# A change to a kernel

A Trainium2 kernel in raw Bass. Each change is traced through the code before it is run; then its result is given, and at the end why.

## The inputs

From the reference program:

~~~python
D_MODEL = 1024
BATCH = 1
SEQ = 256
DEPTH = 2
DEC_BATCH = 1
DEC_SEQ = 64
PAST_LEN = 256
CHUNK = 64
MLA_HEADS = 8
Q_RANK = 256
KV_RANK = 256
NOPE_DIM = 64
ROPE_DIM = 32
V_DIM = 64
ROPE_THETA = 10000.0
Q_BLOCK = 128
ATTN_SCALE = (NOPE_DIM + ROPE_DIM) ** -0.5
MLSTM_HEADS = 4
MLSTM_DH = 128
MLSTM_WIDTH = MLSTM_HEADS * MLSTM_DH
GMLP_GROUPS = 4
GMLP_DG = 128
GMLP_WIDTH = GMLP_GROUPS * GMLP_DG
GMLP_CHUNK = 128
BRANCH_WIDTH = 512
N_BRANCH = 3
N_EXPERTS = 16
N_GROUPS = 4
EXPERTS_PER_GROUP = N_EXPERTS // N_GROUPS
TOP_K = 2
D_EXPERT = 256
D_SHARED = 256
DN_ALPHA = (2 * DEPTH) ** 0.25
DN_BETA = (8 * DEPTH) ** -0.25
EPS = 1e-5
IN_SIZES = (Q_RANK, KV_RANK, ROPE_DIM, MLSTM_WIDTH, MLSTM_WIDTH, MLSTM_WIDTH,
            MLSTM_HEADS, MLSTM_HEADS, MLSTM_WIDTH, GMLP_WIDTH, GMLP_WIDTH, N_BRANCH * D_MODEL)
D_IN = sum(IN_SIZES)
FGATE_OFF = sum(IN_SIZES[:7])
kernel_name = 'streaming_hybrid_mla_mlstm_gmlp_moe'
~~~

The reference program's inputs, by name, type and shape:

~~~text
x_prompt: float32 [1, 256, 1024]
x_sample: float32 [1, 64, 1024]
cache_mla_ckv: float32 [2, 1, 256, 256]
cache_mla_krope: float32 [2, 1, 256, 32]
state_mlstm_c: float32 [2, 1, 4, 128, 128]
state_mlstm_n: float32 [2, 1, 4, 128]
state_mlstm_m: float32 [2, 1, 4]
w_in: float32 [2, 1024, 6696]
b_in: float32 [2, 6696]
q_norm_g: float32 [2, 256]
kv_norm_g: float32 [2, 256]
w_uq: float32 [2, 256, 768]
w_ukv: float32 [2, 256, 1024]
gmlp_ln_g: float32 [2, 512]
gmlp_ln_b: float32 [2, 512]
gmlp_ws: float32 [2, 4, 128, 128]
gmlp_bs: float32 [2, 4, 128]
w_branch: float32 [2, 3, 512, 1024]
w_out: float32 [2, 1024, 1024]
ln1_g: float32 [2, 1024]
ln1_b: float32 [2, 1024]
router_w: float32 [1024, 16]
router_b: float32 [16]
moe_w_gate: float32 [2, 16, 1024, 256]
moe_w_up: float32 [2, 16, 1024, 256]
moe_w_down: float32 [2, 16, 256, 1024]
shared_w_gate: float32 [2, 1024, 256]
shared_w_up: float32 [2, 1024, 256]
shared_w_down: float32 [2, 256, 1024]
ln2_g: float32 [2, 1024]
ln2_b: float32 [2, 1024]
~~~

## The kernel

This version passes the check below. Parts that the changes do not touch are left out, as marked.

~~~python
from contextlib import ExitStack
import concourse.bass as bass
import numpy as np
from concourse import mybir
F32, F16 = mybir.dt.float32, mybir.dt.float16
ALU = mybir.AluOpType
ACT = mybir.ActivationFunctionType
AXX = mybir.AxisListType.X
P = 128
DM, L = 1024, 2
TP, TS, PAST = 256, 64, 256
T = TP + TS
KD = DM // P
# ... lines 14 to 26 left out
WS = 64.0
XS = 4.0
UN = 1.0 / (WS * XS)
# ... lines 30 to 39 left out
SLOTS = 4
LEAD = 3
RAW = 8
BLK = 8 * P
# ... lines 44 to 51 left out
NB = D1 + EXPERTS + 1
assert D1 + EXPERTS + 1 == NB
def slot(l, n):
    return (l * NB + n) % SLOTS
# ... lines 56 to 60 left out
    def __init__(self, ctx, nc, name, per, before=0):
        self.sem, self.per, self.before = ctx.enter_context(nc.semaphore(name)), per, before
    def value(self, layer, n):
        return layer * self.per + (n + self.before)
def build_trunk(nc, d):
    with ExitStack() as ctx:
        def sb(name, shape, dt=F32):
            return ctx.enter_context(nc.sbuf_tensor(name, shape, dt))
        def sig(name, per, before=0):
            return Signal(ctx, nc, name, per, before)
        w32 = sb("w32", [P, RAW, BLK])
        whi = sb("whi", [P, SLOTS, BLK], F16)
        wlo = sb("wlo", [P, SLOTS, BLK], F16)
        xT = sb("xT", [P, KD * T])
        xhi = sb("xhi", [P, KD, T], F16)
# ... lines 76 to 189 left out
        place = sb("place", [P, 3, GROUPS])
        most = sb("most", [P, 1])
        most_i = sb("most_i", [P, 1], mybir.dt.int32)
        ht, h1, h2 = mq, mk, mo
        h_grp = br_hi[:, :].bitcast(F32)[:, 0:2 * PER_GROUP * CAP]
        bank = [ctx.enter_context(nc.psum_tensor(f"bank{i}", [P, 512], F32)) for i in range(8)]
        loaded = [sig(f"loaded{s}", 0) for s in range(RAW)]
        consts_in = sig("consts_in", 0)
        tables_in = sig("tables_in", 0)
# ... lines 199 to 204 stand in the diff
        consts_set = sig("consts_set", 0)
        ws_masked = sig("ws_masked", 1)
        layer_in = sig("layer_in", 16 * 5)
        rows_fr = sig("rows_fr", 16)
        hi_done = sig("hi_done", NB)
        lo_done = sig("lo_done", NB)
        blk_done = sig("blk_done", NB)
        x_hi = sig("x_hi", 2 * KD, KD)
        x_split = sig("x_split", 2 * KD, KD)
# ... lines 214 to 352 left out
                    return qk_ev.sem, qk_ev.value(l, 6 * hf + n - 1)
                return v_ev.sem, v_ev.value(l, 3 * hf + n - 7)
            if i < 13:
                return z_ev.sem, z_ev.value(l, i + 23)
            return z_ev.sem, z_ev.value(l, i + 12)
        block = ctx.enter_context(nc.Block())
        @block.sync
        def _(sp):
            H = KD // 2 * T
# ... lines 362 to 371 stand in the diff
                              (mats16[:, :, :], "mats16")):
                sp.dma_start(dst, d[name]).then_inc(consts_in.sem, 16)
            def front_load():
                for dst, name in ((mmask[:, :], "mmask"), (cosT[:, :], "cos"), (sinT[:, :], "sin")):
                    sp.dma_start(dst, d[name]).then_inc(tables_in.sem, 16)
                sp.dma_start(rows[:, :], d["rows"][0:1, :].broadcast_to([P, 4 * GW])).then_inc(rows_fr.sem, 16)
            def head_load():
                for dst, src in ((cache, d["cache"][0:P, :]), (kr[:, 0:PAST], d["krope"][0:ROPE, :]),
# ... lines 380 to 435 left out
            for n in range(SLOTS, L * NB):
                if n >= RAW:
                    sp.wait_ge(lo_done.sem, n - RAW + 1)
                load(n)
# ... lines 440 to 455 left out
            for c in range(2, KD + 1, 2):
                sp.wait_ge(x_hi.sem, x_hi.value(L, c - KD))
                sp.dma_start(d["y"][:, (c - 2) * T:c * T], xT[:, (c - 2) * T:c * T]
# ... lines 459 to 462 left out
        def _(pool):
# ... lines 464 to 472 left out
            for l in range(L):
                for k in range(2):
                    pool.wait_ge(ln_mean_sb.sem, ln_mean_sb.value(l, k + 1))
                    for c in range(OWN, KD):
                        nc.gpsimd.tensor_tensor(acc[:, c * T:(c + 1) * T], acc[:, c * T:(c + 1) * T],
                                                mu[:, 0, :], ALU.subtract).then_inc(ln_c.sem, 1)
        N_SET = 6
        @block.scalar
        def _(act):
            A = nc.scalar.activation
            def hi_at(l, n):
                n += l * NB
                if n < L * NB:
                    act.wait_ge(loaded[n % RAW].sem, 16 * (n // RAW + 1))
                    if n >= SLOTS:
                        act.wait_ge(blk_done.sem, n + 1 - SLOTS)
                    A(whi[:, n % SLOTS, :], w32[:, n % RAW, :], ACT.Copy, scale=WS
                      ).then_inc(hi_done.sem, 1)
            def ln_scalar(l, k, bias):
# ... lines 492 to 498 left out
                for c in range(KD):
                    act.wait_ge(ln_t.sem, ln_t.value(l, KD * k + c + 1))
                    if l == L - 1 and k == 1:
                        A(xT[:, c * T:(c + 1) * T], xT[:, c * T:(c + 1) * T], ACT.Identity,
                          bias=par_c[:, bias + c:bias + c + 1]).then_inc(x_hi.sem, 1)
                    else:
                        A(xhi[:, c, :], xT[:, c * T:(c + 1) * T], ACT.Identity,
                          bias=par_x[:, bias + c:bias + c + 1]).then_inc(x_hi.sem, 1)
            def square(l, k, c):
                act.wait_ge(y_done.sem, y_done.value(l, KD * k + c + 1))
# ... lines 509 to 521 stand in the diff
            for l in range(0, L):
                def hi_lead(g):
                    hi_at(l, g + LEAD)
                act.preload_act_table_set(LN_EXP)
                act.wait_ge(x_split.sem, x_split.value(l, 0))
                layer_par = par[:, bass.ds(l * NPAR, NPAR)]
                if l:
                    A(par_p[:, :], par_a[:, C_L2B:C_L2B + KD], ACT.Copy).then_inc(prev_set.sem, 1)
                    act.wait_ge(prev_set.sem, prev_set.value(l - 1, 1))
# ... lines 531 to 533 left out
                A(par_x[:, :], layer_par, ACT.Copy, scale=XS).then_inc(pars.sem, 1)
                act.wait_ge(pars.sem, pars.value(l, 1))
                for g in range(5):
                    hi_lead(g + 1)
                    if g == 2:
                        A(x_tail[:, :, 0:TS], xhi[:, :, TP:T], ACT.Copy)
# ... lines 540 to 584 left out
                def latents_hi():
                        act.wait_ge(layer_in.sem, layer_in.value(l, 80))
                        A(kv_hi[:, :, 0:PAST], cache.rearrange("p (k t) -> p k t", k=2), ACT.Copy,
                          scale=XS).then_inc(c_hi.sem, 1)
# ... lines 589 to 602 left out
                for h in range(0, MH):
# ... lines 604 to 608 left out
                    def hi_m(step):
                        hi_at(l, g0 + (step + LEAD))
# ... lines 611 to 647 left out
                    A(br_hi[:, bass.ds((h + 4) * T, T)], hout[:, :], ACT.Copy, scale=XS / 2
                      ).then_inc(bc_hi.sem, 1)
                    act.wait_ge(g_done.sem, g_done.value(l, h + 1))
                    A(br_hi[:, bass.ds((h + 8) * T, T)], gout[:, :], ACT.Copy, scale=XS
# ... lines 652 to 654 left out
                def hi_a(a):
                    hi_at(l, A0 + a + LEAD)
# ... lines 657 to 672 left out
                def v_out_hi(hf):
                    if hf:
                        act.wait_ge(stored.sem, stored.value(l, 16 * 4))
                    for n in range(3):
                        act.wait_ge(*item_done(l, hf, 8 + n))
                        b = item_bank(ITEM0[hf] + 8 + n)
                        for i in (2 * n, 2 * n + 1) if n < 2 else (4,):
                            m = P if i < 4 else TS
                            a = A(v_hl[0:m, hf, i, :, 0, :], b[0:m, (i % 2) * 2 * P:(i % 2 + 1) * 2 * P].rearrange(
                                "p (c n) -> p c n", c=4), ACT.Copy, scale=UN * XS)
# ... lines 683 to 757 left out
                for k in range(0, 3):
                    for j in range(4):
                        hi_at(l, k * 4 + (B0 + j + LEAD))
                for c in range(KD):
                    act.wait_ge(m_used.sem, m_used.value(l, 17 + c))
                    A(mhi[:, c, :], acc[:, c * T:(c + 1) * T], ACT.Copy, scale=UN * XS / 2
# ... lines 764 to 767 left out
                A(rw_hi[:, :, :], rw[:, :, :], ACT.Copy, scale=WS).then_inc(rw_h.sem, 1)
                for c in range(KD):
                    act.wait_ge(m_lo.sem, m_lo.value(l, c + 1))
                    if l:
                        a = A(acc[:, c * T:(c + 1) * T], xT[:, c * T:(c + 1) * T], ACT.Identity,
                              scale=ALPHA / XS, bias=par_p[:, c:c + 1])
                    else:
                        a = A(acc[:, c * T:(c + 1) * T], xT[:, c * T:(c + 1) * T], ACT.Copy, scale=ALPHA)
# ... lines 776 to 798 left out
                def shared_hi(f):
                    act.wait_ge(u_prod.sem, u_prod.value(l, f + 1))
                    A(hhi[:, f * T:(f + 1) * T], h2[:, :], ACT.Copy, scale=UN * UN * XS / 2
# ... lines 802 to 807 left out
                def acc_start(c):
                    a = A(acc[:, c * T:(c + 1) * T], xT[:, c * T:(c + 1) * T], ACT.Identity,
                          scale=ALPHA / XS, bias=par_a[:, C_L1B + c:C_L1B + c + 1])
# ... lines 811 to 816 left out
                def expert_hi(e, W, h0):
                    g0 = e * 4 + (U0 + 4)
                    for f in range(2):
                        hi_at(l, g0 + (2 * f + LEAD))
                        hi_at(l, g0 + (2 * f + 1 + LEAD))
# ... lines 822 to 827 left out
                        A(hhi[:, bass.ds((e * 2 + f) * W + h0, W)], h2[:, 0:W], ACT.Copy,
                          scale=UN * UN * XS / (2 * GS)).then_inc(u_hi.sem, 1)
                fits = act.value_load(most_i[0:1, 0:1]) < CAP + 1
                with act.If(fits):
# ... lines 832 to 849 left out
                    def products_hi(g):
                        act.wait_ge(e_prod.sem, e_prod.value(l, PER_GROUP * (g + 1)))
                        A(hhi[:, H0 + g * GW2:H0 + (g + 1) * GW2], h_grp, ACT.Copy, scale=UN * XS / GS
                          ).then_inc(e_hi.sem, 1)
                    for gg in range(0, GROUPS // 2):
                        for g2 in range(2):
                            act.wait_ge(ot_ps.sem, ot_ps.value(l, gg * 2 + (g2 + 1)))
                            A(slot_tok[0:CAP, bass.ds((gg * 2 + g2) * T, T)], bank[7][0:CAP, 0:T], ACT.Copy,
                              scale=1 / (UN * XS)).then_inc(ot_ev.sem, 1)
                            for qq in range(0, 2):
                                for e2 in range(2):
                                    e = gg * 8 + qq * 2 + (4 * g2 + e2)
                                    g0 = e * 4 + (U0 + 4)
                                    def hi_e(j):
                                        hi_at(l, g0 + (j + LEAD))
# ... lines 865 to 884 left out
                    def group_out(g, g2, hf):
                        act.wait_ge(blk_done.sem, blk_done.value(l, g * 4 + ((D0, D1)[hf] + 5)))
                        A(y_hi[0:CAP, bass.ds(g * 512, 512)], bank[(4, 2)[hf] + g2][0:CAP, :], ACT.Copy,
                          scale=UN * XS).then_inc(yg_hi.sem, 1)
                    for gg in range(0, GROUPS // 2):
                        for g2 in range(2):
                            for j in range(4):
                                n = D0 + 4 + 4 * g2 + j
                                hi_at(l, gg * 8 + n)
                            group_out(gg * 2 + g2, g2, 0)
                    hi_at(l, D1 + 3)
                    for c in range(4):
                        square(l, 1, c)
                    for g in range(GROUPS):
                        for j in range(4):
                            hi_at(l, D1 + 4 + 4 * g + j)
# ... lines 901 to 905 left out
                    hi_at(l, NB + LEAD)
                    act.sem_inc(u_tanh.sem, 2 * EXPERTS)
                    act.sem_inc(u_hi.sem, 2 * EXPERTS)
                with act.Else():
# ... lines 910 to 929 left out
                    for i in range(0, 4):
                        for j in range(4):
                            hi_at(l, i * 4 + (D0 + 1 + j + LEAD))
# ... lines 933 to 935 left out
                    for i in range(0, 3):
                        for j in range(4):
                            hi_at(l, i * 4 + (D1 + 1 + j + LEAD))
                    for j in range(4):
                        hi_lead(D1 + 13 + j)
                    hi_at(l, NB + LEAD)
# ... lines 942 to 946 left out
        def _(dve):
            V = nc.vector
            def lo_at(l, n):
                n += l * NB
                if n < L * NB:
                    dve.wait_ge(hi_done.sem, n + 1)
                    V.scalar_tensor_tensor(wlo[:, n % SLOTS, :], w32[:, n % RAW, :], WS,
                                           whi[:, n % SLOTS, :], ALU.mult, ALU.subtract
                                           ).then_inc(lo_done.sem, 1)
            def ln_vector(l, k, gain, bias):
                last = l == L - 1 and k == 1
                par_g = par_c if last else par_x
                def scaled(c):
                    if c >= OWN:
                        dve.wait_ge(ln_c.sem, ln_c.value(l, (KD - OWN) * k + c - OWN + 1))
                    V.scalar_tensor_tensor(xT[:, c * T:(c + 1) * T], acc[:, c * T:(c + 1) * T],
                                           par_g[:, gain + c:gain + c + 1], ln_r, ALU.mult, ALU.mult
                                           ).then_inc(ln_t.sem, 1)
                def split(c):
                    dve.wait_ge(x_hi.sem, x_hi.value(l, KD * k + c + 1))
                    V.scalar_tensor_tensor(xlo[:, c, :], xT[:, c * T:(c + 1) * T],
                                           par_x[:, bias + c:bias + c + 1], xhi[:, c, :],
                                           ALU.add, ALU.subtract).then_inc(x_split.sem, 1)
                dve.wait_ge(ln_musq.sem, ln_musq.value(l, k + 1))
                dve.wait_ge(ln_ps.sem, ln_ps.value(l, k + 1))
                V.tensor_tensor(bank[SQ_BANK[k]][:, 0:T], bank[SQ_BANK[k]][:, 0:T], mu[:, 1, :], ALU.subtract)
# ... lines 973 to 975 left out
                for c in range(OWN):
                    V.tensor_tensor(acc[:, c * T:(c + 1) * T], acc[:, c * T:(c + 1) * T], mu[:, 0, :], ALU.subtract)
# ... lines 978 to 1002 left out
                    add_square(l, k, c)
                if k == 1 and c == KD - 2:
                    add_square(l, k, 4)
                if k == 1 and c == KD - 1:
                    add_square(l, k, 5)
                    add_square(l, k, 6)
            def add_square(l, k, c):
                dve.wait_ge(y_sq.sem, y_sq.value(l, KD * k + c + 1))
# ... lines 1011 to 1022 stand in the diff
                def lo_lead(g):
                    n = g + LEAD
                    lo_at(l, n)
                lo_lead(1)
                dve.wait_ge(z_ev.sem, z_ev.value(l, 1))
                V.tensor_copy(r_f[:, 0, :], zf[32:32 + MH, 0, :])
                dve.drain()
                V.scalar_tensor_tensor(r_f[:, 1, :], r_f[:, 0, :], -1.0, r_f[:, 0, :], ALU.mult, ALU.max
                                       ).then_inc(f_abs.sem, 1)
# ... lines 1032 to 1038 left out
                V.scalar_tensor_tensor(r_f[:, 0, :], r_f[:, 0, :], 0.0, r_f[:, 3, :], ALU.min,
                                       ALU.subtract)
# ... lines 1041 to 1043 left out
                V.tensor_tensor(r_a, zf[0:MH, 0, :], r_b, ALU.subtract)
# ... lines 1045 to 1065 left out
                V.tensor_tensor(r_x[:, 2, :], r_x[:, 0, :], r_b, ALU.subtract)
# ... lines 1067 to 1114 left out
                def latents_lo():
                        dve.wait_ge(c_hi.sem, c_hi.value(l, 1))
                        V.scalar_tensor_tensor(kv_lo[:, :, 0:PAST], cache.rearrange("p (k t) -> p k t", k=2),
                                               XS, kv_hi[:, :, 0:PAST], ALU.mult, ALU.subtract
# ... lines 1119 to 1123 left out
                        V.scalar_tensor_tensor(cq_lo[:, 0, :], znorm[:, 0, :], par_x[:, C_QG:C_QG + 1],
                                               cq_hi[:, 0, :], ALU.mult, ALU.subtract)
                        V.scalar_tensor_tensor(cq_lo[:, 1, :], znorm[:, 1, :], par_x[:, C_QG + 1:C_QG + 2],
                                               cq_hi[:, 1, :], ALU.mult, ALU.subtract).then_inc(c_lo.sem, 1)
                        dve.wait_ge(c_hi.sem, c_hi.value(l, 3))
                        V.scalar_tensor_tensor(kv_lo[:, 0, PAST:KEYS], znorm[:, 2, :],
                                               par_x[:, C_KVG:C_KVG + 1], kv_hi[:, 0, PAST:KEYS], ALU.mult,
                                               ALU.subtract)
                        V.scalar_tensor_tensor(kv_lo[:, 1, PAST:KEYS], znorm[:, 3, :],
                                               par_x[:, C_KVG + 1:C_KVG + 2], kv_hi[:, 1, PAST:KEYS], ALU.mult,
                                               ALU.subtract).then_inc(c_lo.sem, 1)
                for h in range(0, MH):
                    g0 = h * MPER + M0
                    def lo_m(step):
                        lo_at(l, g0 + (step + LEAD))
# ... lines 1139 to 1194 left out
                    for i, (t0, n) in enumerate(TILES):
                        V.scalar_tensor_tensor(vg[0:n, i, :], gvt[0:n, i, bass.ds(h * P, P)],
                                               stat[0:n, i, 0:1], rows[0:n, bass.ds(h * P + 2 * GW, P)],
                                               ALU.subtract, ALU.mult)
# ... lines 1199 to 1230 left out
                    V.scalar_tensor_tensor(br_lo[:, bass.ds((h + 4) * T, T)], hout[:, :], XS / 2,
                                           br_hi[:, bass.ds((h + 4) * T, T)], ALU.mult, ALU.subtract
                                           ).then_inc(bc_lo.sem, 1)
                    dve.wait_ge(bc_hi.sem, bc_hi.value(l, h * 2 + 2))
                    V.scalar_tensor_tensor(br_lo[:, bass.ds((h + 8) * T, T)], gout[:, :], XS,
                                           br_hi[:, bass.ds((h + 8) * T, T)], ALU.mult, ALU.subtract
                                           ).then_inc(bc_lo.sem, 1)
                def lo_a(a):
                    lo_at(l, A0 + a + LEAD)
# ... lines 1240 to 1251 left out
                def v_out_lo(hf):
                    if hf:
                        dve.wait_ge(c_stored.sem, c_stored.value(l, 32 * MH))
                    for n in range(3):
                        dve.wait_ge(v_hi.sem, v_hi.value(l, 3 * hf + n + 1))
                        b = item_bank(ITEM0[hf] + 8 + n)
                        for i in (2 * n, 2 * n + 1) if n < 2 else (4,):
                            m = P if i < 4 else TS
                            a = V.scalar_tensor_tensor(
                                v_hl[0:m, hf, i, :, 1, :], b[0:m, (i % 2) * 2 * P:(i % 2 + 1) * 2 * P].rearrange(
                                    "p (c n) -> p c n", c=4), UN * XS, v_hl[0:m, hf, i, :, 0, :],
                                ALU.mult, ALU.subtract)
                        a.then_inc(v_ev.sem, 1)
                def columns_lo(u):
                    dve.wait_ge(t_hi.sem, t_hi.value(l, u + 1))
                    if u % 3 < 2:
                        V.scalar_tensor_tensor(prob_t[:, u % 2, 1, :], bank[6][:, 0:3 * P], PS,
                                               prob_t[:, u % 2, 0, :], ALU.mult, ALU.subtract
                                               ).then_inc(t_lo.sem, 1)
                    else:
                        V.scalar_tensor_tensor(prob_t[:, u % 2, 1, 0:2 * P], bank[6][:, 0:2 * P], PS,
                                               prob_t[:, u % 2, 0, 0:2 * P], ALU.mult, ALU.subtract)
                        V.scalar_tensor_tensor(prob_t[0:TS, u % 2, 1, 2 * P:3 * P], bank[6][0:TS, 2 * P:3 * P],
                                               PS, prob_t[0:TS, u % 2, 0, 2 * P:3 * P], ALU.mult, ALU.subtract
# ... lines 1276 to 1285 left out
                def out_lo(p):
                    dve.wait_ge(o_hi.sem, o_hi.value(l, p + 1))
                    V.scalar_tensor_tensor(br_lo[:, p * T:(p + 1) * T], half_sum[:, :], 1 / PS,
                                           br_hi[:, p * T:(p + 1) * T], ALU.mult, ALU.subtract
# ... lines 1290 to 1359 left out
                for c in range(KD):
                    dve.wait_ge(m_hi.sem, m_hi.value(l, c + 1))
                    V.scalar_tensor_tensor(mlo[:, c, :], acc[:, c * T:(c + 1) * T], UN * XS / 2,
                                           mhi[:, c, :], ALU.mult, ALU.subtract).then_inc(m_lo.sem, 1)
# ... lines 1364 to 1367 left out
                V.scalar_tensor_tensor(rw_lo[:, :, :], rw[:, :, :], WS, rw_hi[:, :, :], ALU.mult,
                                       ALU.subtract).then_inc(rw_l.sem, 1)
# ... lines 1370 to 1471 left out
                def hidden_lo(n, W, c0, gate):
                    dve.wait_ge(u_hi.sem, u_hi.value(l, n + 1))
                    scale = UN * UN * XS / (2 if gate is None else 2 * GS)
                    V.scalar_tensor_tensor(hlo[:, bass.ds(c0, W)], h2[:, 0:W], scale,
                                           hhi[:, bass.ds(c0, W)], ALU.mult, ALU.subtract
# ... lines 1477 to 1480 left out
                V.scalar_tensor_tensor(gt_lo[:, :, :], rt[:, 7], GS, gt_hi[:, :, :], ALU.mult,
                                       ALU.subtract).then_inc(gt_l.sem, 1)
# ... lines 1483 to 1488 left out
                def expert_lo(e, W):
                    g0 = e * 4 + (U0 + 4)
                    for f in range(2):
                        lo_at(l, g0 + (2 * f + LEAD))
                        lo_at(l, g0 + (2 * f + 1 + LEAD))
# ... lines 1494 to 1501 left out
                with dve.If(fits):
# ... lines 1503 to 1506 left out
                    V.tensor_tensor(gate_lo[0:EXPERTS, :], bank[4][0:EXPERTS, 0:GROUPS * CAP], gate_hi[0:EXPERTS, :],
                                    ALU.subtract).then_inc(g_lo.sem, 1)
                    W2 = 2 * CAP
                    def products_lo(g):
                        dve.wait_ge(e_hi.sem, e_hi.value(l, g + 1))
                        V.scalar_tensor_tensor(hlo[:, H0 + g * GW2:H0 + (g + 1) * GW2], h_grp, UN * XS / GS,
                                               hhi[:, H0 + g * GW2:H0 + (g + 1) * GW2], ALU.mult,
                                               ALU.subtract).then_inc(e_lo.sem, 1)
                    def two(ap):
                        return ap.rearrange("p (f n) -> p f n", f=2)
                    for ee in range(0, EXPERTS // 2):
                        for e2 in range(2):
                            e = ee * 2 + e2
                            g0 = e * 4 + (U0 + 4)
                            def lo_e(j):
                                lo_at(l, g0 + (j + LEAD))
# ... lines 1523 to 1545 left out
                    def group_out(g, g2, hf):
                        dve.wait_ge(yg_hi.sem, yg_hi.value(l, g + (4 * hf + 1)))
                        V.scalar_tensor_tensor(y_lo[0:CAP, bass.ds(g * 512, 512)],
                                               bank[(4, 2)[hf] + g2][0:CAP, :], UN * XS,
                                               y_hi[0:CAP, bass.ds(g * 512, 512)], ALU.mult, ALU.subtract
                                               ).then_inc(yg_lo.sem, 1)
                    for gg in range(0, GROUPS // 2):
                        for g2 in range(2):
                            for j in range(4):
                                n = D0 + 4 + 4 * g2 + j
                                lo_at(l, gg * 8 + n)
                            group_out(gg * 2 + g2, g2, 0)
                    lo_at(l, D1 + 3)
                    half_out(0)
                    for g in range(GROUPS):
                        for j in range(4):
                            lo_at(l, D1 + 4 + 4 * g + j)
# ... lines 1563 to 1567 left out
                    lo_at(l, NB + LEAD)
                with dve.Else():
# ... lines 1570 to 1574 left out
                    V.tensor_tensor(gate_lo[0:EXPERTS, 0:T], gate32[:, :], gate_hi[0:EXPERTS, 0:T],
                                    ALU.subtract).then_inc(g_lo.sem, 1)
# ... lines 1577 to 1579 left out
                    for i in range(0, 4):
                        for j in range(4):
                            lo_at(l, i * 4 + (D0 + 1 + j + LEAD))
# ... lines 1583 to 1585 left out
                    for i in range(0, 3):
                        for j in range(4):
                            lo_at(l, i * 4 + (D1 + 1 + j + LEAD))
# ... lines 1589 to 1592 left out
                    lo_at(l, NB + LEAD)
                    ln_vector(l, 1, C_L2G, C_L2B)
        @block.tensor
        def _(pe):
            M = nc.tensor.matmul
            TR = nc.tensor.transpose
            def group(out, subs, s, rhs):
                n = 0
                for k, sub in enumerate(subs):
                    for w, part in ((whi, 0), (whi, 1), (wlo, 0)):
                        ins = M(out, w[:, s, sub * P:(sub + 1) * P], rhs(part, k), start=(n == 0),
# ... lines 1604 to 1606 left out
            def x_rhs(part, k):
                return (xlo if part else xhi)[:, k, :]
            def ready(l, n):
                pe.wait_ge(lo_done.sem, lo_done.value(l, n + 1))
            def z_block(l, n, s, b):
                ready(l, n)
                group(bank[b][:, 0:T], range(8), s, x_rhs).then_inc(blk_done.sem, 1)
            def tok_block(l, n, s, b):
                ready(l, n)
                pe.wait_ge(tail_set.sem, tail_set.value(l, 1))
                for i, (t0, m) in enumerate(TILES[0:2]):
                    j = 0
                    for k in range(KD):
                        for x, w in ((xhi, whi), (xhi, wlo), (xlo, whi)):
                            M(bank[b][0:m, i * P:(i + 1) * P], x[:, k, t0:t0 + m],
                              w[:, s, k * P:(k + 1) * P], start=(j == 0), stop=(j == 3 * KD - 1))
                            j += 1
                for k in range(KD):
                    for w in (whi, wlo):
                        ins = M(bank[b][:, 2 * P:3 * P], x_tail[:, k, :], w[:, s, k * P:(k + 1) * P],
                                start=(k == 0 and w is whi), stop=(k == KD - 1 and w is wlo))
                ins.then_inc(blk_done.sem, 1)
            def unread(b, n):
                for _ in range(n):
                    M(bank[b][:, 0:T], mats16[:, 0, :], exp_sel[:, 0:T], start=True, stop=True)
            def stats(l, k):
                def squares():
                    pe.wait_ge(sq_sum.sem, sq_sum.value(l, (KD - 2) * (k + 1)))
                    return M(bank[SQ_BANK[k]][:, 0:T], ones_dm[:, :], var[:, 1, :], start=(k == 0), stop=(k == 1))
                pe.wait_ge(y_sum.sem, y_sum.value(l, k + 1))
                M(bank[MEAN_BANK][:, 0:T], ones_dm[:, :], var[:, 0, :], start=True, stop=False)
                if k == 0:
                    squares()
                for c in range(SUMMED[k] + 1, KD):
                    pe.wait_ge(y_done.sem, y_done.value(l, KD * k + c + 1))
                    a = M(bank[MEAN_BANK][:, 0:T], ones_dm[:, :], acc[:, c * T:(c + 1) * T], start=False,
# ... lines 1643 to 1645 left out
                a = M(bank[SQ_BANK[k]][:, 0:T], ones_dm[:, :], ysq[:, (KD - 1) % 4, :], start=(k == 1), stop=(k == 0))
# ... lines 1647 to 1651 left out
            def hi_passes(places, k):
                for b, s in places:
                    for w in (whi, wlo):
                        M(bank[b][:, 0:T], w[:, s, k * P:(k + 1) * P], xhi[:, k, :],
                          start=(k == 0 and w is whi), stop=False)
            def lo_passes(b, s, ready_x=None):
                for k in range(KD):
                    if ready_x is not None:
                        pe.wait_ge(x_split.sem, ready_x(k))
                    a = M(bank[b][:, 0:T], whi[:, s, k * P:(k + 1) * P], xlo[:, k, :], start=False,
# ... lines 1662 to 1668 stand in the diff
                    pe.wait_ge(z_ev.sem, z_ev.value(l, n))
                for g in range(5):
                    if g >= 4:
                        z_wait(g - 3)
                    if l and g < 3:
                        if g:
                            continue
                        ready(l, 2)
                        for k in range(KD):
                            pe.wait_ge(x_hi.sem, x_hi.value(l, k + 1 - KD))
                            hi_passes(((0, slot(l, 0)), (1, slot(l, 1)), (2, slot(l, 2))), k)
# ... lines 1680 to 1693 stand in the diff
                for i in range(4):
                    g = 5 + i
                    if g - 4 < 5:
                        z_wait(g - 3)
                    tok_block(l, g, slot(l, g), g % 4)
                    if i == 0:
                        for k in range(2):
                            pe.wait_ge(sq_c.sem, sq_c.value(l, k + 1))
                            for c in range(2):
                                a = M(bank[4 + k][:, 0:T], ones_dm[:, :], ysq[:, 2 * k + c, :],
                                      start=(c == 0), stop=(c == 1))
                            a.then_inc(rms_ps.sem, 1)
                for h in range(0, MH):
# ... lines 1707 to 1729 left out
                    for i, (t0, n) in enumerate(TILES):
                        a = M(bank[5][0:n, i * P:i * P + n], mk[:, t0:t0 + n], mq[:, t0:t0 + n],
# ... lines 1732 to 1738 left out
                    for c, (t0, n) in enumerate(TILES):
                        a = M(bank[6][:, c * (DH + 1):(c + 1) * (DH + 1)], k_tok[0:n, c, :],
# ... lines 1741 to 1746 left out
                    for i, (t0, n) in enumerate(TILES):
                        M(bank[4][:, t0:t0 + n], v_tok[0:n, i, :], att[0:n, i, 0:n], start=True, stop=not i)
                        if i:
                            M(bank[4][:, t0:t0 + n], c_st[:, (0, 0, 4)[i], 0:DH], q_in[:, t0:t0 + n],
                              start=False, stop=True)
                    pe.wait_ge(den_set.sem, den_set.value(l, h + 1))
                    M(bank[5][:, 0:T], ones[:, :], den_in[:, :], start=True, stop=True
# ... lines 1754 to 1757 left out
                    for i, (t0, n) in enumerate(TILES):
                        off = h * P
                        a = M(bank[6][:, t0:t0 + n], vg[0:n, i, :], ws_t[0:n, bass.ds(off, n)],
# ... lines 1761 to 1766 left out
                def queries(hf):
                    ready(l, A0 + 4 * hf)
                    for n, j in enumerate((2, 3, 0, 1)):
                        a = group(item(ITEM0[hf] + n)[:, 0:T], (2 * j, 2 * j + 1), slot(l, A0 + 4 * hf),
                                  lambda part, k: (cq_lo if part else cq_hi)[:, k, :])
                        a.then_inc((qkv_ps if n < 3 else blk_done).sem, 1)
                def keys(hf):
                    ready(l, A0 + 4 * hf + 1)
                    for n in range(4):
                        k0 = (n % 2) * KH
                        group(item(ITEM0[hf] + 4 + n)[:, 0:KH], (2 * (n // 2), 2 * (n // 2) + 1),
                              slot(l, A0 + 4 * hf + 1),
                              lambda part, k: (kv_lo if part else kv_hi)[:, k, k0:k0 + KH]
                              ).then_inc(qkv_ps.sem, 1)
                def vals(hf):
                    s1 = slot(l, A0 + 4 * hf + 1)
                    for n in range(3):
                        b = item(ITEM0[hf] + 8 + n)
                        for i in (2 * n, 2 * n + 1) if n < 2 else (4,):
                            m = P if i < 4 else TS
                            j = 0
                            for k in range(2):
                                for x, w in ((kv_hi, whi), (kv_hi, wlo), (kv_lo, whi)):
                                    a = M(b[0:m, (i % 2) * 2 * P:(i % 2 + 1) * 2 * P],
# ... lines 1791 to 1795 left out
                def gate(a):
                    j = gate_index(a)
                    ready(l, A0 + a)
                    group(item(11 + j if j < 2 else 22 + j)[:, 0:T], range(8), slot(l, A0 + a), x_rhs
                          ).then_inc(blk_done.sem, 1)
                def scores(u):
# ... lines 1802 to 1816 left out
                    if r < 2:
                        hh = 2 * p + r
                        for q in range(2):
                            a = M(b[:, P * q:P * q + P * (q + 1)],
                                  q_att[0:KATT, hf, hh, P * q:P * (q + 1)],
                                  k_att[hf][0:KATT, hh, PAST:PAST + P * (q + 1)], start=True, stop=True)
                    else:
                        for r_ in range(2):
                            hh = 2 * p + r_
                            for o, k0, n in ((0, 0, PAST), (PAST, PAST + TP, TS)):
                                a = M(b[TS * r_:TS * (r_ + 1), o:o + n], q_att[0:KATT, hf, hh, TP:T],
# ... lines 1828 to 1838 left out
                def values(u):
# ... lines 1840 to 1845 left out
                    def weigh(out, kt, rows_, hh, at, first, last):
                        pair = v_hl[0:rows_, hf, kt, hh, :, :].rearrange("p a n -> p (a n)")
                        for y in range(2):
                            a = M(out, pair, prob_t[0:rows_, u % 2, y, at], start=(first and y == 0),
                                  stop=(last and y == 1))
                        return a
                    if r < 2:
                        o, _, _ = out_part(u // 3, r, 0)
# ... lines 1854 to 1856 left out
                    else:
                        for r_ in range(2):
                            o, _, _ = out_part(u // 3, r_, 1)
# ... lines 1860 to 1887 left out
                for n, k in enumerate(BRANCHES):
# ... lines 1889 to 1891 left out
                    for j in range(4):
                        ready(l, n * 4 + (B0 + j))
                        for i in range(2):
# ... lines 1895 to 1898 left out
                            a = group(item_bank(34 + c)[:, 0:T], range(4 * i, 4 * i + 4), slot(l, B0 + j),
                                      lambda part, kt: (br_lo if part else br_hi)[
# ... lines 1901 to 1903 left out
                ready(l, O0 + 2)
                for k in range(KD):
                    pe.wait_ge(m_hi.sem, m_hi.value(l, k + 1))
                    for c in range(3):
                        for w in (whi, wlo):
                            M(out_bank(c)[:, 0:T], w[:, slot(l, O0 + c), k * P:(k + 1) * P],
                              mhi[:, k, :], start=(k == 0 and w is whi), stop=False)
                for c in range(3):
                    for k in range(KD):
                        if c == 0:
                            pe.wait_ge(m_lo.sem, m_lo.value(l, k + 1))
                        a = M(out_bank(c)[:, 0:T], whi[:, slot(l, O0 + c), k * P:(k + 1) * P],
                              mlo[:, k, :], start=False, stop=(k == KD - 1))
                    a.then_inc(blk_done.sem, 1)
                for c in range(3, KD):
                    ready(l, O0 + c)
                    if c == 7:
                        pe.wait_ge(y_done.sem, y_done.value(l, 4))
                    for k in range(KD):
                        for w, m in ((whi, mhi), (whi, mlo), (wlo, mhi)):
                            a = M(out_bank(c)[:, 0:T], w[:, slot(l, O0 + c), k * P:(k + 1) * P],
                                  m[:, k, :], start=(k == 0 and w is whi and m is mhi),
                                  stop=(k == KD - 1 and w is wlo))
# ... lines 1927 to 1931 left out
                ready(l, U0 + 2)
                def router(k, passes):
                    for i in range(3):
                        t0 = min(i * P, T - P)
                        for x, w in passes:
                            a = M(bank[(4, 5, 7)[i]][:, i * EXPERTS:(i + 1) * EXPERTS], x[:, k, t0:t0 + P],
                                  w[:, k, :], start=(k == 0 and x is xhi and w is rw_hi),
# ... lines 1939 to 1941 left out
                for k in range(KD):
                    pe.wait_ge(x_hi.sem, x_hi.value(l, k + 1))
                    hi_passes(places, k)
                    router(k, ((xhi, rw_hi), (xhi, rw_lo)))
                for k in range(KD):
                    pe.wait_ge(x_split.sem, x_split.value(l, k + 1))
# ... lines 1948 to 1951 left out
                ready(l, U0 + 3)
                for n in range(12):
                    part, half, t0 = n // 6, n // 3 % 2, min(n % 3 * P, T - P)
# ... lines 1955 to 1958 left out
                    for c in range(4):
                        a = M(bank[4 + n % 3][:, c * P:(c + 1) * P],
                              (xlo if part else xhi)[:, 4 * half + c, t0:t0 + P], EYE, start=True,
                              stop=True)
                    a.then_inc(xt_ps.sem, 1)
                    if 2 < n < 11:
                        k = n - 3
                        for w, xp in ((whi, 0), (whi, 1), (wlo, 0)):
                            a = M(bank[UPB[3]][:, 0:T], w[:, slot(l, U0 + 3), k * P:(k + 1) * P], x_rhs(xp, k),
# ... lines 1968 to 2279 left out
~~~

## The check

Each version is built for the chip and then run in the instruction-level simulator with its race detector on. The run must end, and the outputs must be finite and agree with the reference within bounds. A version can fail by a data race, a semaphore race, a deadlock, NaN or inf, wrong values, a read of memory that it has not written, or a refusal by the build. The simulator fills memory that was never written with NaN and refuses most reads of bytes that still belong to an earlier tile.

## Change 1, to the kernel above

~~~diff
--- before.py
+++ after.py
@@ -199,6 +199,9 @@
         router_in = sig("router_in", 0)
         x_in = sig("x_in", 0)
         x_in2 = sig("x_in2", 0)
+        first_in = [sig(f"first_in{n}", 0) for n in range(2)]
+        first_hi = sig("first_hi", 0)
+        first_lo = sig("first_lo", 0)
         par_in = sig("par_in", 0)
         stored = sig("stored", 16 * 4, 1)
         c_stored = sig("c_stored", 32 * MH, 1)
@@ -362,10 +365,14 @@
             def load(n):
                 sp.dma_start(w32[:, n % RAW, :], d["w"][n * P:(n + 1) * P, :]
                              ).then_inc(loaded[n % RAW].sem, 16)
-            load(0)
+            C = KD // 2 * P
+            sp.dma_start(w32[:, 0, 0:C], d["w"][0:P, 0:C]).then_inc(first_in[0].sem, 16)
             sp.dma_start(xT[:, 0:H], d["x"][:, 0:H]).then_inc(x_in.sem, 16)
+            sp.dma_start(w32[:, 0, C:KD * P], d["w"][0:P, C:KD * P]).then_inc(loaded[0].sem, 16)
             sp.dma_start(xT[:, H:KD * T], d["x"][:, H:KD * T]).then_inc(x_in2.sem, 16)
-            for n in range(1, SLOTS):
+            sp.dma_start(w32[:, 1, 0:C], d["w"][P:2 * P, 0:C]).then_inc(first_in[1].sem, 16)
+            sp.dma_start(w32[:, 1, C:KD * P], d["w"][P:2 * P, C:KD * P]).then_inc(loaded[1].sem, 16)
+            for n in range(2, SLOTS):
                 load(n)
             sp.dma_start(par[:, :], d["par"]).then_inc(par_in.sem, 16)
             for dst, name in ((ident[:, :], "ident"), (scan_keep[:, :], "scan_keep"), (m_init[:, :], "m_init"),
@@ -509,13 +516,24 @@
                 if c >= 4:
                     act.wait_ge(sq_sum.sem, sq_sum.value(l, (KD - 2) * k + max(1, c - 4)))
                 A(ysq[:, c % 4, :], acc[:, c * T:(c + 1) * T], ACT.Square).then_inc(y_sq.sem, 1)
-            hi_at(0, 0)
+            C = KD // 2 * P
+            def first_half(n):
+                act.wait_ge(first_in[n].sem, 16)
+                A(whi[:, n, 0:C], w32[:, n, 0:C], ACT.Copy, scale=WS).then_inc(first_hi.sem, 1)
+            def second_half(n):
+                act.wait_ge(loaded[n].sem, 16)
+                A(whi[:, n, C:KD * P], w32[:, n, C:KD * P], ACT.Copy, scale=WS).then_inc(hi_done.sem, 1)
+            first_half(0)
             act.wait_ge(x_in.sem, 16)
-            for c in range(KD):
-                if c == KD // 2:
-                    act.wait_ge(x_in2.sem, 16)
+            for c in range(KD // 2):
                 A(xhi[:, c, :], xT[:, c * T:(c + 1) * T], ACT.Copy, scale=XS).then_inc(x_hi.sem, 1)
-            for n in range(1, LEAD + 1):
+            second_half(0)
+            act.wait_ge(x_in2.sem, 16)
+            for c in range(KD // 2, KD):
+                A(xhi[:, c, :], xT[:, c * T:(c + 1) * T], ACT.Copy, scale=XS).then_inc(x_hi.sem, 1)
+            first_half(1)
+            second_half(1)
+            for n in range(2, LEAD + 1):
                 hi_at(0, n)
             act.wait_ge(consts_set.sem, N_SET)
             act.wait_ge(par_in.sem, 16)
@@ -1011,12 +1029,24 @@
                 dve.drain()
                 V.tensor_tensor(var[:, 1, :], ysq[:, 0, :] if c == 1 else var[:, 1, :], ysq[:, c % 4, :],
                                 ALU.add).then_inc(sq_sum.sem, 1)
-            lo_at(0, 0)
-            for c in range(KD):
+            C = KD // 2 * P
+            def lo_half(n, a, b, from_, done, value):
+                dve.wait_ge(from_.sem, value)
+                V.scalar_tensor_tensor(wlo[:, n, a:b], w32[:, n, a:b], WS, whi[:, n, a:b], ALU.mult,
+                                       ALU.subtract).then_inc(done.sem, 1)
+            def x_lo(c):
                 dve.wait_ge(x_hi.sem, c + 1)
                 V.scalar_tensor_tensor(xlo[:, c, :], xT[:, c * T:(c + 1) * T], XS, xhi[:, c, :],
                                        ALU.mult, ALU.subtract).then_inc(x_split.sem, 1)
-            for n in range(1, LEAD + 1):
+            lo_half(0, 0, C, first_hi, first_lo, 1)
+            for c in range(KD // 2):
+                x_lo(c)
+            lo_half(0, C, KD * P, hi_done, lo_done, 1)
+            for c in range(KD // 2, KD):
+                x_lo(c)
+            lo_half(1, 0, C, first_hi, first_lo, 2)
+            lo_half(1, C, KD * P, hi_done, lo_done, 2)
+            for n in range(2, LEAD + 1):
                 lo_at(0, n)
             dve.wait_ge(consts_set.sem, N_SET)
             for l in range(0, L):
@@ -1662,7 +1692,7 @@
                           stop=(k == KD - 1))
                 a.then_inc(blk_done.sem, 1)
             pe.wait_ge(consts_set.sem, N_SET)
-            for _ in range(16):
+            for _ in range(11):
                 M(bank[7][:, 0:P], ones[:, :], ones_dm[:, :], start=True, stop=True)
             for l in range(0, L):
                 def z_wait(n):
@@ -1680,14 +1710,18 @@
                         for n in range(3):
                             lo_passes(n, slot(l, n), (lambda k: x_split.value(l, k + 1 - KD)) if n == 0 else None)
                         continue
-                    if g:
+                    if g > 1:
                         z_block(l, g, slot(l, g), g % 4)
                         continue
-                    ready(l, 0)
                     for k in range(KD):
-                        pe.wait_ge(x_split.sem, x_split.value(l, k + 1 - KD))
+                        if k == 0:
+                            pe.wait_ge(first_lo.sem, g + 1)
+                        if k == KD // 2:
+                            ready(l, g)
+                        if g == 0:
+                            pe.wait_ge(x_split.sem, x_split.value(l, k + 1 - KD))
                         for w, part in ((whi, 0), (whi, 1), (wlo, 0)):
-                            a = M(bank[0][:, 0:T], w[:, 0, k * P:(k + 1) * P], x_rhs(part, k),
+                            a = M(bank[g][:, 0:T], w[:, g, k * P:(k + 1) * P], x_rhs(part, k),
                                   start=(k == 0 and w is whi and part == 0),
                                   stop=(k == KD - 1 and w is wlo))
                     a.then_inc(blk_done.sem, 1)
~~~

### Trace

1. The diff, hunk by hunk.
 - Declarations: adds semaphores `first_in0`, `first_in1`, `first_hi` and `first_lo`.
 - Sync: the loads of blocks 0 and 1 into `w32[:, 0/1, :]` become two column halves each. `first_in[n]` signals the first half and `loaded[n]` the second. Full loads now run for n = 2, 3.
 - ACT: `whi[:, 0/1]` is written in halves, signalled by `first_hi` and `hi_done`. The `xhi` copies are split around `second_half(0)`.
 - DVE: `wlo[:, 0/1]` is written in halves, signalled by `first_lo` and `lo_done`. The `xlo` splits are interleaved.
 - PE warm-up on bank 7: 16 trips become 11.
 - PE layer 0: g = 0 and g = 1 both use the inline loop, with bank g, slot g and a half-way wait.

2. Do the halves cover the slot? `BLK = 8 * P` = 1024 and `KD = DM // P` = 8, so `C` = 4·128 = 512 and `KD * P` = 1024. Columns 0:512 and 512:1024 tile each row of `w32`, `whi` and `wlo`. The DRAM source is `d["w"][0:P, ...]` for block 0 and `d["w"][P:2 * P, ...]` for block 1, the same rows as `load(0)` and `load(1)`. Every byte is written once.

3. Does `loaded` still count correctly? `loaded[0]` gets 16 from the second half of block 0, and `load(8)` brings it to 32. `hi_at(0, 8)` waits for 16·(8//8+1) = 32. `loaded[1]` gets 16, then 32 from `load(9)`. The first halves do not touch these semaphores. Had both halves shared one semaphore, a wait could be met by a mixture of engine completions. The Trainium skill's DMA page warns that two DMAs in flight on one semaphore can satisfy a wait before the data has landed. Here each in-flight half has its own semaphore, and each wait is for the full 16.

4. Can `load(8)` overwrite `w32[:, 0, 0:C]` while a half is still in use? Sync waits `lo_done.sem, n - RAW + 1` = 1.
 - That increment belongs to `lo_half(0, C, KD * P, hi_done, lo_done, 1)`.
 - The first-half read, `lo_half(0, 0, C, first_hi, first_lo, 1)`, stands earlier on DVE with four `x_lo` instructions between. The Trainium skill's TensorE page calls VectorE's queue strict FIFO, and its VectorE page has the next op start after the pipe empties behind a finished op.
 - In that queue order, the first-half read is behind before `lo_done` rises.
 - ACT's read of the first half precedes `first_hi` = 1, which DVE awaited. The first DMA's write precedes it through `first_in[0]` ≥ 16.
 For `load(9)` the value is 2, signalled by `lo_half(1, C, ...)`. The first half of block 1 is directly before it on DVE: a read of `w32`, with nothing reading its result. The last-instruction-carries-the-signal form is ordered by the FIFO execution.

5. ACT values.
 - `first_half(0)` waits `first_in[0]` ≥ 16 and makes `first_hi` = 1.
 - `xhi` 0..3 wait `x_in` ≥ 16, which covers `xT[:, 0:H]` with `H` = 4·T, exactly chunks 0..3. `x_hi` reaches 4.
 - `second_half(0)` makes `hi_done` = 1.
 - `x_in2` is awaited before chunks 4..7, and `x_hi` reaches 8.
 - `first_half(1)` makes `first_hi` = 2, and `second_half(1)` makes `hi_done` = 2.
 - `hi_at(0, 2)` and `hi_at(0, 3)` take `hi_done` to 4, with no `blk_done` wait since n < 4.
 The following `hi_lead(1)` is block 4, unchanged.

6. DVE values.
 - `first_hi` ≥ 1 leads to `first_lo` = 1.
 - `x_lo(0..3)` wait `x_hi` ≥ 1..4 and take `x_split` to 4.
 - `hi_done` ≥ 1 leads to `lo_done` = 1.
 - `x_lo(4..7)` take `x_split` to 8.
 - `first_hi` ≥ 2 leads to `first_lo` = 2, and `hi_done` ≥ 2 to `lo_done` = 2.
 - `lo_at(0, 2)` waits `hi_done` ≥ 3, and `lo_at(0, 3)` waits for 4.
 Operands are fp32 and fp16 in SBUF, both inputs over the whole partition range, like the existing `lo_at`. No instruction here reads an output of a preceding DVE one.

7. Is there a cycle at start-up? The sync issues wait for nothing, the ACT prologue waits only for DMAs, and the DVE prologue waits only for ACT in ACT's own order. PE waits for `consts_set`, as before. The producers of `consts_set` are partly left out, and the diff does not touch them. Then comes `act.wait_ge(x_split.sem, x_split.value(l, 0))` = 8, which DVE supplies without needing anything later from ACT. No cycle appears.

8. PE, layer 0, g = 0.
 - k = 0 waits `first_lo` ≥ 1 and `x_split` ≥ 0·16 + (1 − 8 + 8) = 1. It reads `whi[:, 0, 0:128]`, `wlo[:, 0, 0:128]`, `xhi[:, 0]` and `xlo[:, 0]`.
 - k = 3 reads columns 384:512, the end of the first half.
 - k = 4 calls `ready(0, 0)`, so `lo_done` ≥ 1, before columns 512:640. It also waits `x_split` ≥ 5.
 - k = 7 waits for 8.
 Is `whi` ordered as well as `wlo`? DVE read `whi` only after `first_hi` or `hi_done`, so `first_lo` and `lo_done` carry ACT's write with them.

9. PE, g = 1.
 - k = 0 waits `first_lo` ≥ 2. Both increments come from DVE in order, so 2 means block 1.
 - k = 4 calls `ready(0, 1)`, `lo_done` ≥ 2.
 - There is no `x_split` wait, since the guard is `if g == 0`. The same PE stream already passed `x_split` ≥ 8 at g = 0, so all of `xhi` and `xlo` is present.
 - `w[:, g, ...]` with g = 1 is `slot(0, 1)` = 1, and `bank[g]` is the old `g % 4` = 1.

10. Accumulation flags: start is set at k = 0 with `whi`, part 0, and stop at k = 7 with `wlo`. `group` uses the same order of three products per k, so bank 1 gets the same sum. Only one group is open in each bank.

11. Do `blk_done` counts survive? `a.then_inc(blk_done.sem, 1)` sits after the k loop inside the g loop, so g = 0 gives 1 and g = 1 gives 2. The branch `if g > 1` calls `z_block` for 2, 3 and 4. `hi_at(0, 4)` rewrites `whi[:, 0]` after `blk_done` ≥ 1, and `hi_at(0, 5)` rewrites slot 1 after ≥ 2. DVE's rewrites of `wlo` wait for `hi_done` 5 and 6, behind those.

12. Could layer 1 fall into the inline loop and read slot g wrongly? With l = 1 and g < 3, both paths end in `continue`. g = 3 and 4 take `z_block`. The layer-0-only waits on `first_lo` are therefore never used at layer 1.

13. Warm-up: each trip overwrites bank 7 columns 0:128 with `start=True`. Eleven trips leave the same data and bits as sixteen.

14. Names: `C` becomes local to three functions. Printed uses are `C_QG` and the like, which are different names; a bare `C` in the omitted lines cannot be seen. Four more semaphores are drawn, and the total cannot be formed from the printed lines.

15. Forecast: no fault is found. The riskiest new access is PE reading half-filled slots. For columns 0:512 it is closed by `pe.wait_ge(first_lo.sem, g + 1)`, and for the rest by `ready(l, g)` at `k == KD // 2`. The next risk, reuse of `w32` slot 0, is closed by `lo_done` rising only on the second half. A pass is expected.

Verdict before the run: it passes the check (chance of passing: 93 in 100).

### Result

The version passed the check. It also gave the right result on a Trainium2 chip.

## Why change 1 passed

A near version failed with a semaphore race:

~~~text
SemaphoreRace: Activation (I-897) waits for semaphore $113 first_in >= 16, which can be met by SP (I-52) (incremented it to 16) and also by SP (I-56) (incremented it to 32): on hardware the wait may pass after either.
~~~

From that version to this one:

~~~diff
--- before.py
+++ after.py
@@ -200,5 +200,5 @@
         x_in = sig("x_in", 0)
         x_in2 = sig("x_in2", 0)
-        first_in = sig("first_in", 0)
+        first_in = [sig(f"first_in{n}", 0) for n in range(2)]
         first_hi = sig("first_hi", 0)
         first_lo = sig("first_lo", 0)
@@ -367,9 +367,9 @@
                              ).then_inc(loaded[n % RAW].sem, 16)
             C = KD // 2 * P
-            sp.dma_start(w32[:, 0, 0:C], d["w"][0:P, 0:C]).then_inc(first_in.sem, 16)
+            sp.dma_start(w32[:, 0, 0:C], d["w"][0:P, 0:C]).then_inc(first_in[0].sem, 16)
             sp.dma_start(xT[:, 0:H], d["x"][:, 0:H]).then_inc(x_in.sem, 16)
             sp.dma_start(w32[:, 0, C:KD * P], d["w"][0:P, C:KD * P]).then_inc(loaded[0].sem, 16)
             sp.dma_start(xT[:, H:KD * T], d["x"][:, H:KD * T]).then_inc(x_in2.sem, 16)
-            sp.dma_start(w32[:, 1, 0:C], d["w"][P:2 * P, 0:C]).then_inc(first_in.sem, 16)
+            sp.dma_start(w32[:, 1, 0:C], d["w"][P:2 * P, 0:C]).then_inc(first_in[1].sem, 16)
             sp.dma_start(w32[:, 1, C:KD * P], d["w"][P:2 * P, C:KD * P]).then_inc(loaded[1].sem, 16)
             for n in range(2, SLOTS):
@@ -519,5 +519,5 @@
             C = KD // 2 * P
             def first_half(n):
-                act.wait_ge(first_in.sem, 16 * (n + 1))
+                act.wait_ge(first_in[n].sem, 16)
                 A(whi[:, n, 0:C], w32[:, n, 0:C], ACT.Copy, scale=WS).then_inc(first_hi.sem, 1)
             def second_half(n):
@@ -1693,5 +1693,5 @@
                 a.then_inc(blk_done.sem, 1)
             pe.wait_ge(consts_set.sem, N_SET)
-            for _ in range(16):
+            for _ in range(11):
                 M(bank[7][:, 0:P], ones[:, :], ones_dm[:, :], start=True, stop=True)
             for l in range(0, L):
~~~

The easiest place to break was the completion count of the first halves. SP starts `w32[:, 0, 0:C]` and later `w32[:, 1, 0:C]` with no wait between them, so both transfers can be in flight together. The near version put both on one `first_in`, and ACT waited `16 * (n + 1)`. The message names that case: `first_in >= 16` in Activation I-897 can be met by SP I-52 or by SP I-56. The value 16 is n = 0, so the wait is the one in `first_half(0)`.

The DMA page gives the mechanism. The engines of a transfer finish independently, so some increments of the second can fill the count of the first before all of block 0's first half has landed. `whi[:, 0, 0:C]` could then be made from stale `w32`. That outcome on a chip is not run.

The rule, from the message and the DMA page, is that two transfers in flight need separate semaphores when a wait is meant for one of them alone. Here `first_in[0]` and `first_in[1]` each receive one increment of 16, and `act.wait_ge(first_in[n].sem, 16)` has one possible source.

Further on, `first_lo` ≥ g + 1 covers columns 0:512 and `ready(l, g)` at `k == KD // 2` covers 512:1024. `first_hi` and `first_lo` may be shared between blocks because a single engine increments each, in queue order.

The trace in hindsight. Step 3 decided it: "each in-flight half has its own semaphore, and each wait is for the full 16". It argued this mainly from `loaded`; the near run shows the same hazard on `first_in`.

Step 4 is false in two places. "has the next op start after the pipe empties" drops the page's limit: a Vector op that is not held starts earlier. In-order execution on DVE is what remains. "with nothing reading its result" is wrong too: PE reads `wlo[:, 1, 0:C]` after `first_lo` ≥ 2.

Step 7 is also too strong in saying that "the ACT prologue waits only for DMAs" and the DVE prologue only for ACT: after the block copies and splits both also wait for `consts_set` ≥ `N_SET`, ACT before its `x_split` wait.

Steps 7 and 14 rested partly on left-out lines: the producers of `consts_set`, any other use of `C`, and the semaphore total. The result settles these doubts for this version; the build accepted it, and it ran correctly in the simulator and on the chip.

To carry over. When a load is split so that an early part can be used sooner, check that no two DMAs that can be in flight together increment the same semaphore when a wait counts one of them and not the other, even if the waits use rising multiples of 16.
